# A change to a kernel

A Trainium2 kernel in Tile. Each change is traced through the code before it is run; then its result is given, and at the end why.

## The inputs

From the reference program:

~~~python
D_MODEL = 1024
BATCH = 1
SEQ = 1024
DEPTH = 1
NSA_HEADS = 8
NSA_GROUPS = 2
NSA_HPG = NSA_HEADS // NSA_GROUPS
NSA_DH = 64
CMP_STRIDE = 16
CMP_LEN = 2 * CMP_STRIDE
CMP_HIDDEN = 128
SEL_BLOCK = 64
SEL_TOPK = 16
WINDOW = 512
NSA_QBLOCK = 64
FORCE_BONUS = 1e4
RET_HEADS = 8
RET_DK = 64
RET_DV = 64
RET_CHUNK = 128
ROPE_BASE = 10000.0
D_FF = 2816
EPS = 1e-6
NEG = -1e30
NSA_QW = NSA_HEADS * NSA_DH
NSA_KVW = NSA_GROUPS * NSA_DH
RET_QW = RET_HEADS * RET_DK
RET_VW = RET_HEADS * RET_DV
IN_WIDTHS = [NSA_QW, NSA_KVW, NSA_KVW, NSA_KVW, NSA_KVW, NSA_KVW, NSA_KVW, 3 * NSA_HEADS,
             RET_QW, RET_QW, RET_VW, RET_VW, D_MODEL, D_MODEL]
IN_W = sum(IN_WIDTHS)
kernel_name = "hybrid_nsa_retention_macaron_adaln"
_drawn_inputs = setup_inputs
def setup_inputs(seed: int = 0) -> dict:
    key = jax.random.key(seed)
    ks = jax.random.split(key, 26)
    f32 = jnp.float32
    L, D = DEPTH, D_MODEL
    def nrm(k, shape, s):
        return jax.random.normal(k, shape, f32) * s
    return {
        "x": nrm(ks[0], (BATCH, SEQ, D), 1.0),
        "c": nrm(ks[1], (BATCH, D), 1.0),
        "ada_w": nrm(ks[2], (L, D, 9 * D), D ** -0.5),
        "ada_b": nrm(ks[3], (L, 9 * D), 0.01),
        "norm1_w": 1.0 + nrm(ks[4], (L, D), 0.02),
        "ffn1_w_in": nrm(ks[5], (L, D, 2 * D_FF), D ** -0.5),
        "ffn1_w_out": nrm(ks[6], (L, D_FF, D), D_FF ** -0.5),
        "norm2_w": 1.0 + nrm(ks[7], (L, D), 0.02),
        "w_in": nrm(ks[8], (L, D, IN_W), D ** -0.5),
        "cmp_k_pe": nrm(ks[9], (L, CMP_LEN, NSA_DH), 0.1),
        "cmp_k_w1": nrm(ks[10], (L, CMP_LEN * NSA_DH, CMP_HIDDEN), (CMP_LEN * NSA_DH) ** -0.5),
        "cmp_k_w2": nrm(ks[11], (L, CMP_HIDDEN, NSA_DH), CMP_HIDDEN ** -0.5),
        "cmp_v_pe": nrm(ks[12], (L, CMP_LEN, NSA_DH), 0.1),
        "cmp_v_w1": nrm(ks[13], (L, CMP_LEN * NSA_DH, CMP_HIDDEN), (CMP_LEN * NSA_DH) ** -0.5),
        "cmp_v_w2": nrm(ks[14], (L, CMP_HIDDEN, NSA_DH), CMP_HIDDEN ** -0.5),
        "ret_norm_w": 1.0 + nrm(ks[15], (L, RET_VW), 0.02),
        "w_nsa_up": nrm(ks[16], (L, NSA_QW, D), NSA_QW ** -0.5),
        "w_ret_up": nrm(ks[17], (L, RET_VW, D), RET_VW ** -0.5),
        "w_out": nrm(ks[18], (L, D, D), D ** -0.5),
        "norm3_w": 1.0 + nrm(ks[19], (L, D), 0.02),
        "ffn2_w_in": nrm(ks[20], (L, D, 2 * D_FF), D ** -0.5),
        "ffn2_w_out": nrm(ks[21], (L, D_FF, D), D_FF ** -0.5),
        "final_norm_w": 1.0 + nrm(ks[22], (D,), 0.02),
    }
def setup_inputs(seed=0):
    import zlib
    import numpy as np
    out = dict(_drawn_inputs(seed))
    spreads = {}
    factors = {'ada_b': 4.023,
     'norm1_w': 6.464,
     'norm2_w': 5.112,
     'cmp_k_pe': 75.323,
     'cmp_v_pe': 43.816,
     'ret_norm_w': 25.144,
     'norm3_w': 23.668,
     'final_norm_w': 22.243}
    for name, (base, spread) in spreads.items():
        noise = np.random.default_rng([zlib.crc32(name.encode()), seed]).standard_normal(out[name].shape)
        drawn = base * np.exp(spread * noise) if base else spread * noise
        out[name] = __import__('jax').numpy.asarray(drawn.astype(out[name].dtype))
    for name, factor in factors.items():
        out[name] = (out[name] * factor).astype(out[name].dtype)
    return out
~~~

## The kernel

This version passes the check below. Parts that the changes do not touch are left out, as marked.

~~~python
import itertools
import math
from contextlib import ExitStack
import numpy as np
import concourse.bass as bass
import concourse.tile as tile
from concourse import mybir
F32 = mybir.dt.float32
F32R = mybir.dt.float32r
AF = mybir.ActivationFunctionType
ALU = mybir.AluOpType
AX = mybir.AxisListType
PSUM = bass.MemoryType.PSUM
DRAM = bass.MemoryType.DRAM
P = 128
T = 1024
D = 1024
KD = D // P
NT = T // P
H2 = 512
F = 2816
NF = F // P
EPS = 1e-6
LAG = 500
REG1 = 4
WF = (4, 4)
WM = (3, 3)
LB = 2
RB = 2
FN = "po"
PG = (9, 8, 0)
MN = 0
BW = 6
BP = 5
RI = 1
RG = 2
RK = 2
XC = 5
W0 = 4
KS = 1
W1 = 1
# ... lines 42 to 47 stand in the diff
PREF = ("raw", "u0h", "u0l", "u1h", "u1l")
REG2 = 2
NS = 3
HP = None
TD = 1
PD = 1
SUBP = 1
PN = 0
PB = ((0, 1), (1, 1), (0, 2), (1, 2), (0, 0), (1, 0))
NL = 2
LATE = 3
FILL = ((6, 5, 4), (6, 5, 3, 2, 1, 0), (6, 5, 4, 3, 2, 1), (7, 6, 5, 4, 3))
SL = 300
PL = 1
X1, X2 = 2, 4
NPT = 3
def drain(*gens):
    for g in gens:
        for _ in g:
            pass
def weave(main, fill, n):
    done = 0
    for i, _ in enumerate(main, 1):
        while done < i * n:
            next(fill, None)
            done += 1
def f32(ap):
    return ap.bitcast(F32)
class Layer:
    def __init__(self, ctx, tc, ins, out):
        self.ctx, self.tc, self.nc, self.I, self.out = ctx, tc, tc.nc, ins, out
    def setup(self):
        nc, I = self.nc, self.I
        const = self.ctx.enter_context(self.tc.tile_pool(name="const", bufs=1))
        self.const = const
        self.ident = const.tile([P, P], F32, name="ident")
        nc.sync.dma_start(self.ident, I["k_ident"])
        self.ones = const.tile([P, P], F32, name="ones")
        nc.vector.memset(self.ones, 1.0)
        self.eps = const.tile([P, 1], F32, name="eps")
        nc.vector.memset(self.eps, EPS)
        self.junk = const.tile([P, 1], F32, name="junk")
        self.cols = const.tile([P, 104], F32, name="cols")
        self.silu_c = const.tile([P, KD], F32, name="silu_c")
        self.mod = const.tile([P, 72], F32, name="mod")
        self.ab = const.tile([P, 9, KD], F32, name="ab")
    def columns(self, pool, ps):
        nc, I = self.nc, self.I
        rows = pool.tile([P, P], F32, name="ada_acc", bufs=1)
        nc.scalar.dma_start(rows[80:88, :], I["c"].rearrange("o (j p) -> (o j) p", p=P))
        nc.scalar.dma_start(rows[0:72, :], I["ada_b"].rearrange("o (j p) -> (o j) p", p=P))
        nc.scalar.dma_start(rows[72:80, :], I["norm1_w"].rearrange("o (j p) -> (o j) p", p=P))
        pt = ps.tile([P, H2], F32, name="po")
        nc.tensor.transpose(pt[:, :88], rows[:88, :], self.ident[:88, :88])
        nc.vector.tensor_copy(self.cols[:, :88], pt[:, :88])
        nc.scalar.activation(self.silu_c, self.cols[:, 80:88], AF.Silu)
    def more_columns(self, ps):
        nc = self.nc
        rows = self.tmp.tile([P, P], F32, name="t1", bufs=2)
        for i, n in enumerate(("norm2_w", "norm3_w")):
            nc.sync.dma_start(rows[8 * i:8 * i + 8, :], self.I[n].rearrange("o (j p) -> (o j) p", p=P))
        pt = ps.tile([P, H2], F32, name="po")
        nc.tensor.transpose(pt[:, :16], rows[:16, :], self.ident[:16, :16])
        nc.vector.tensor_copy(self.cols[:, 80:96], pt[:, :16])
    def scale_pair(self, e, pool, ps):
        nc = self.nc
        w = pool.tile([P, KD, 2 * P], F32, name="fw", bufs=4)
        aw = self.I["ada_w"][0].rearrange("(k p) n -> p k n", p=P)
        nc.sync.dma_start(w, aw[:, :, D + 2 * e * P:D + 2 * (e + 1) * P])
        yield
        acc = self.tmp.tile([P, 2 * P], F32, name="t2", bufs=2)
        for k in range(KD):
            s = self.silu_c[:, k:k + 1]
            if k == 0:
                nc.vector.tensor_scalar(acc, w[:, k, :], s, None, op0=ALU.mult)
            else:
                nc.vector.scalar_tensor_tensor(acc, w[:, k, :], s, acc, op0=ALU.mult, op1=ALU.add)
        pm = ps.tile([P, H2], F32, name="pm")
        for i in range(2):
            nc.tensor.matmul(pm[:, i:i + 1], acc[:, i * P:(i + 1) * P], self.ones[:, 0:1], start=True, stop=True)
        m = self.mod[:, 8 + 2 * e:10 + 2 * e]
        nc.vector.tensor_add(m, pm[:, 0:2], self.cols[:, 8 + 2 * e:10 + 2 * e])
        nc.vector.scalar_tensor_tensor(self.ab[:, 1, 2 * e:2 * e + 2], m, 1.0, self.cols[:, 72 + 2 * e:74 + 2 * e],
                                       op0=ALU.add, op1=ALU.mult)
    def shift(self, pool):
        nc = self.nc
        acc = None
        for k in range(0, KD, 2):
            w = pool.tile([P, 2, D], F32, name="fw", bufs=4)
            nc.sync.dma_start(w, self.I["ada_w"][0].rearrange("(k p) n -> p k n", p=P)[:, k:k + 2, 0:D])
# ... lines 138 to 140 left out
            if acc is not None:
                (nc.vector if k == KD - 2 else nc.gpsimd).tensor_add(a, a, acc)
            acc = a
        return acc
    def ada(self, j, pool, ps):
        nc = self.nc
        acc = pool.tile([P, D], F32, name="ada_acc", bufs=1)
        for k in range(KD):
            w = self.W.tile([P, D], F32, name="raw", bufs=self.wr)
            nc.sync.dma_start(w, self.I["ada_w"][0, k * P:(k + 1) * P, j * D:(j + 1) * D])
            s = self.silu_c[:, k:k + 1]
            if k == 0:
                nc.vector.tensor_scalar(acc, w, s, None, op0=ALU.mult)
            else:
                nc.vector.scalar_tensor_tensor(acc, w, s, acc, op0=ALU.mult, op1=ALU.add)
        m = pool.tile([P, KD], F32, name="ada_m", bufs=2)
        for g in range(2):
            pm = ps.tile([P, 4, P], F32, name="po")
            for i in range(4):
                nc.tensor.transpose(pm[:, i, :], acc[:, (4 * g + i) * P:(4 * g + i + 1) * P], self.ident)
            nc.vector.tensor_reduce(m[:, 4 * g:4 * g + 4], pm, axis=AX.X, op=ALU.add)
        self.ada_end(j, m)
    def ada_end(self, j, pm):
# ... lines 164 to 167 left out
        if kind == 1:
            nc.vector.scalar_tensor_tensor(self.ab[:, j, :], m, 1.0, self.cols[:, 72 + 8 * i:80 + 8 * i],
                                           op0=ALU.add, op1=ALU.mult)
        elif kind == 2:
            nc.vector.tensor_scalar(self.ab[:, j, :], m, 1.0 if i == 1 else 0.5, None, op0=ALU.mult)
    def load_x(self, pool, ps, hf, state, xb, junk):
# ... lines 174 to 177 left out
        for t in range(4 * hf, 4 * hf + 4):
            x = xb[:, t - 4 * hf, :]
            nc.sync.dma_start(x, self.I["x"][0, t * P:(t + 1) * P, :])
# ... lines 181 to 190 left out
    def squares(self, d, hf, pool, state):
        nc = self.nc
        h = self.hT[d][:, hf * H2:(hf + 1) * H2]
        if hf not in state:
# ... lines 195 to 227 left out
    def norm_u(self, i, hf, u, d, bc, shift=True, pool_lo=2):
        nc = self.nc
        s = slice(hf * H2, (hf + 1) * H2)
        a = self.ab[:, 3 * i + 1, d:d + 1]
        uh, ul = u[hf][0][:, d, :], u[hf][1][:, d, :]
        t = self.tmp.tile([P, H2], F32, name="tn", bufs=2)
        nc.vector.scalar_tensor_tensor(t, self.hT[d][:, s], a, bc, op0=ALU.mult, op1=ALU.mult)
# ... lines 235 to 258 left out
    def weights(self, src, shape):
        raw = self.W.tile(shape, F32, name="raw", bufs=self.wr)
        i = self.nc.sync.dma_start(raw, src)
# ... lines 262 to 273 left out
    def combine(self, u, pool, us, first):
        nc = self.nc
        T2, T3, T4 = [tuple(pool.tile([P, 4, H2], F32R, name="t%d%s" % (i, x)) for x in "hl") for i in (2, 3, 4)]
# ... lines 277 to 300 left out
    def wset(self, src, ca, cb, pool):
        nc = self.nc
        raw = []
        for c in (ca, cb):
            raw.append(self.W.tile([P, KD, P], F32, name="raw", bufs=self.wr))
            nc.sync.dma_start(raw[-1], src[:, :, c:c + P])
# ... lines 307 to 314 left out
        a1, a2 = put(a)
# ... lines 316 to 322 left out
        s1, s2 = put(s)
        s3, s4 = put(r)
        b2, = put(b[:, 4:8])
        return a1, a2, s4, b2, s1, s2, s3
    def wset_n(self, src, ca, cb, pool):
        nc = self.nc
        n = 2 * P
        def load(r, c):
            t = self.W.tile([P, 4, n], F32, name="raw", bufs=self.wr)
            nc.sync.dma_start(t, src[:, 4 * r:4 * r + 4, c:c + n])
# ... lines 333 to 339 left out
        b1, b2, a1, a2 = load(0, cb), load(1, cb), load(0, ca), load(1, ca)
        s1, s2 = [pool.tile([P, 4, n], F32, name="S", bufs=2) for _ in range(2)]
        ws = {1: put(a1), 2: put(a2)}
        nc.gpsimd.tensor_add(s1, b1, b2)
        nc.gpsimd.tensor_sub(s2, s1, a1)
        ws[6] = put(s2)
        nc.gpsimd.tensor_sub(b1, a1, b1)
        ws[7] = put(b1)
        ws[4] = put(b2)
        ws[5] = put(s1)
        nc.gpsimd.tensor_sub(s2, a2, s2)
# ... lines 351 to 388 left out
    def set_t(self, src, ca, cb, us, pool, sink):
        ws = self.wset(src, ca, cb, pool)
# ... lines 391 to 395 left out
    def set_n(self, src, ca, cb, us, pool, sink):
        ws = self.wset_n(src, ca, cb, pool)
# ... lines 398 to 411 left out
    def hidden(self, src, f, us, pool):
        nc = self.nc
        last = []
        def sink(n, hf, t):
# ... lines 416 to 425 left out
            nc.sync.dma_start(self.d_g[f, :, hf * H2:(hf + 1) * H2], g)
        drain(self.set_t(src, f * P, F + f * P, us, pool, sink))
    def ffn(self, i, w_in, w_out, u, state, reg, first=None, norms=(), then=iter(()), side=()):
# ... lines 429 to 433 left out
        def gated(pp, hf, f, bias=None):
# ... lines 435 to 441 left out
            nc.sync.dma_start(self.d_g[f, :, hf * H2:(hf + 1) * H2], sa)
# ... lines 443 to 456 left out
        def seven():
            for d in range(KD):
                nc.sync.dma_start(self.d_h[d], self.hT[d])
            self.c_h.close()
            pool = self.pool(c_s, "seven%d" % i, "right")
            us = []
            comb = self.combine(u, pool, us, pool)
            next(comb)
            return pool, us, comb
        fs = range(2)
        if first is not None:
            next(first)
            ws = []
            for f in fs:
                ws.append(load(f))
                next(first)
            pps = [self.psA.tile([P, 2, H2], F32, name="s") for f in fs]
            pps = [[pp[:, x, :] for x in range(2)] for pp in pps]
            blocks(first, pps, ws)
            next(first)
            p1 = [self.psO.tile([P, H2], F32, name="po") for x in range(2)]
            for p, w in zip(p1, ws[0]):
                self.mm_u(p, w, u, 1)
            bhl = next(first)
            hp = self.tc.high_priority()
            hp.__enter__()
            pb = self.psO.tile([P, 4, P], F32, name="po")
            for x, w in enumerate(ws[0] + ws[1]):
                for q in range(2):
                    for k in range(KD):
                        nc.tensor.matmul(pb[0:2, x, :], bhl[:, k, :], w[q][:, k, :],
                                         start=q == 0 and k == 0, stop=q == 1 and k == KD - 1)
            rows = self.tmp.tile([P, 4, P], F32, name="t1", bufs=2)
            nc.scalar.copy(rows[0:2], pb[0:2])
            for x in range(4):
                nc.tensor.transpose(pb[:, x, 0:2], rows[0:2, x, :], self.ident[:2, :2])
            bias = self.normp.tile([P, 4], F32, name="bias")
            nc.vector.tensor_reduce(bias, pb[:, :, 0:2], axis=AX.X, op=ALU.add)
            hp.__exit__(None, None, None)
            p2 = [self.psO.tile([P, H2], F32, name="po")]
            self.mm_u(p2[0], ws[1][0], u, 1)
            for x, (f, pp) in enumerate(zip(fs, pps)):
                gated(pp, 0, f, bias[:, 2 * x:2 * x + 2])
            gated(p1, 1, 0, bias[:, 0:2])
            p2.append(self.psO.tile([P, H2], F32, name="po"))
            self.mm_u(p2[1], ws[1][1], u, 1)
            gated(p2, 1, 1, bias[:, 2:4])
            drain(first)
            pool, us, comb = seven()
        else:
            self.sub = nc.gpsimd
            ws = [load(f) for f in fs]
            self.sub = nc.vector
            pps = [[self.psO.tile([P, H2], F32, name="po") for x in range(2)] for f in fs]
            blocks(norms[0], pps, ws)
            drain(*norms)
            pool, us, comb = seven()
            for pp, f in zip(pps, fs):
                gated(pp, 0, f)
            for wab, f in zip(ws, fs):
                plain(wab, 1, f)
        for f in range(2, reg):
            wab = load(f)
            for hf in range(2):
                plain(wab, hf, f)
        drain(comb)
        for f in range(reg, NF):
            self.hidden(wi, f, us, pool)
            if side and (f - reg) % 2 == SD:
                side.pop(0)()
        c_s.close()
        self.open_h("hT_%d" % i)
        c_a = ExitStack()
        pool = self.pool(c_a, "acc%d" % i, "right")
        acc = {q: pool.tile([P, 4, H2], F32, name="acc%d" % q) for q in (1, 6, 7, 5)}
        acc = {q: [a[:, d, :] for d in range(4)] for q, a in acc.items()}
        slots = []
        for x in SLOTS:
            if x == "raw":
                t = self.W.tile([P, 2, H2], F32, name=x, bufs=self.wr)
# ... lines 537 to 545 stand in the diff
            prs.append([(o + k, o + m + k) for k in range(m)])
            o += 2 * m
        chunks = prs
        have = have or {}
        todo = []
        for c, prs in enumerate(chunks):
            groups = [("a1", "b11"), ("a2", "b21"), ("b1", "b2", "s1", "b12"), ("b22",)]
            if c == len(chunks) - 1:
                groups.append(groups.pop(1))
            for names in groups:
# ... lines 556 to 573 stand in the diff
                key, src = todo.pop(0)
                if key == "h":
                    d, hf = src
                    nc.sync.dma_start(self.hT[d][:, hf * H2:(hf + 1) * H2], self.d_h[d, :, hf * H2:(hf + 1) * H2])
                    continue
                if key in have:
                    continue
                take(key)
                if src is not None:
                    nc.sync.dma_start(have[key][1], src)
        def take(key):
            x = 0
            if key[0] == len(chunks) - 1:
                late = key[2] in ("a2", "b22")
                x = min(range(len(free)), key=lambda x: (free[x][0].startswith("u0") == late, x))
            have[key] = free.pop(x)
        unit, done = [0], []
        def ops(c, k, q):
            g = lambda n: have[c, k, n][1]
            drop = lambda n: free.append(have.pop((c, k, n)))
            ren = lambda a, b: have.__setitem__((c, k, b), have.pop((c, k, a)))
            pool = nc.gpsimd
            if q == 5:
                pool.tensor_add(g("s1"), g("b1"), g("b2"))
                pool.tensor_sub(g("b11"), g("b12"), g("b11"))
                ren("b11", "t1")
            elif q == 7:
                pool.tensor_sub(g("b1"), g("a1"), g("b1"))
                ren("b1", "s3")
                pool.tensor_sub(g("b12"), g("b22"), g("b12"))
                ren("b12", "t3")
            elif q == 6:
                pool.tensor_sub(g("s1"), g("s1"), g("a1"))
                ren("s1", "s2")
                pool.tensor_sub(g("t1"), g("b22"), g("t1"))
                ren("t1", "t2")
                drop("a1")
            n = {1: ("a1", "b11"), 2: ("a2", "b21"), 3: ("s4", "b22"), 4: ("b2", "t4"), 5: ("s1", "t1"),
                 6: ("s2", "t2"), 7: ("s3", "t3")}[q]
            w = self.W.tile([P, 2, 2, H2], F32R, name="wp", bufs=self.wb)
            u = unit[0]
            unit[0] += 1
            res = []
            for x in range(2):
                nc.scalar.copy(w[:, x, 0], g(n[x]))
                eng = pool if u % SPN == SPN - 1 and x == 0 else nc.vector
                eng.tensor_sub(w[:, x, 1], g(n[x]), f32(w[:, x, 0]))
                res.append((w[:, x, 0], w[:, x, 1]))
            done.append((c, k, q))
            if q in (2, 6) and (c, k, 8 - q) in done:
                pool.tensor_sub(g("b21"), g("b21"), g("t2"))
                ren("b21", "t4")
                pool.tensor_sub(g("a2"), g("a2"), g("s2"))
                ren("a2", "s4")
                drop("s2")
                drop("t2")
            if q in (3, 4, 7):
                for x in n:
                    drop(x)
            return res
        def res(r, hf, d, x, end=False):
            self.residual(i, 4 * r + d, hf, x)
            if end:
                self.squares(4 * r + d, hf, self.normp, state)
        def post(q, d, p, c, last):
            A = {x: acc[x][d] for x in acc}
            if q in (2, 3, 4):
                res(q == 4, q == 3, d, p, last)
                return
            if q == 6 and last:
                res(1, 0, d, p)
                nc.scalar.copy(A[1], p)
                return
            if c == 0:
                nc.scalar.copy(A[q], p)
            else:
                nc.vector.tensor_add(A[q], A[q], p)
            if not last:
                return
# ... lines 653 to 657 left out
            elif q == 7:
# ... lines 659 to 662 left out
        def second(d):
            A = {x: acc[x][d] for x in acc}
# ... lines 665 to 669 left out
        for c, prs in enumerate(chunks):
            last = c == len(chunks) - 1
            m = len(prs)
            for j, q in enumerate((1, 5, 7, 6, 2, 4, 3) if last else (1, 2, 5, 7, 6, 4, 3)):
                if (len(chunks) - 1 - c + j) % 2 == 0:
# ... lines 675 to 682 left out
                if q == 3 and last and m <= self.wb:
                    xs = [ops(c, k, q) for k in range(m)]
                    for d in range(4):
# ... lines 686 to 688 left out
                        next(then, None)
                        next(then, None)
# ... lines 691 to 701 left out
                if last and q == 4:
                    next(then, None)
                    for d in range(4, KD):
                        self.squares(d, 1, self.normp, state)
                elif last and q == 6:
                    for d in range(4):
                        second(d)
    def residual(self, i, d, hf, po):
        h = self.hT[d][:, hf * H2:(hf + 1) * H2]
        self.nc.vector.scalar_tensor_tensor(h, po, self.ab[:, 3 * i + 2, d:d + 1], h, op0=ALU.mult, op1=ALU.add)
# ... lines 712 to 744 left out
    def compress(self, keep, pool):
# ... lines 746 to 750 left out
        for b, n in enumerate("kv"):
            kst = pool.tile([P, 2, T], F32, name="kst", bufs=1)
            src = self.d_c[b].rearrange("(g d) t -> d g t", g=2)
            nc.sync.dma_start(kst[0:64], src)
            nc.sync.dma_start(kst[64:128, :, 0:T - 1], src[:, :, 1:T])
            w1 = pool.tile([P, 16, P], F32, name="w1", bufs=2)
            nc.sync.dma_start(w1, self.I["cmp_%s_w1" % n][0].rearrange("(o p) n -> p o n", p=P))
            w2 = pool.tile([P, 64], F32, name="w2", bufs=2)
            nc.sync.dma_start(w2, self.I["cmp_%s_w2" % n][0])
            pe = pool.tile([16, P], F32, name="pe", bufs=1)
            nc.sync.dma_start(pe, self.I["cmp_%s_pe" % n][0].rearrange("(o s) d -> o (s d)", s=2))
# ... lines 762 to 765 left out
            acc = pool.tile([P, P], F32, name="pea", bufs=1)
            nc.vector.tensor_scalar(acc, w1[:, 0, :], peT[:, 0:1], None, op0=ALU.mult)
            for o in range(1, 16):
                nc.vector.scalar_tensor_tensor(acc, w1[:, o, :], peT[:, o:o + 1], acc, op0=ALU.mult, op1=ALU.add)
            pb = self.psR.tile([P, H2], F32, name="pt")
            nc.tensor.matmul(pb[:, 0:1], acc, self.ones[:, 0:1], start=True, stop=True)
# ... lines 772 to 801 left out
    def ret_core(self, r, pool):
        nc, I = self.nc, self.I
        rc = {}
        for n, shape, src in (("dec", [P, 2, 2, P], I["k_dec"][:, 2 * r:2 * r + 2]), ("qdec", [P, 2, P], I["k_qdec"][:, 2 * r:2 * r + 2]),
                              ("kdec", [P, 4], I["k_kdec"][:, 4 * r:4 * r + 4]), ("cdec", [P, 2], I["k_cdec"][:, 2 * r:2 * r + 2])):
            rc[n] = pool.tile(shape, F32, name="rc_" + n)
            nc.sync.dma_start(rc[n], src)
        state = pool.tile([P, 2, 64], F32, name="state", bufs=2)
        xs = []
        for c in range(NT):
# ... lines 812 to 816 left out
            nc.sync.dma_start(cs, I["k_cs"][c])
# ... lines 818 to 854 left out
                new = pool.tile([P, 2, 64], F32, name="state", bufs=2)
# ... lines 856 to 910 left out
        for hf in range(2):
# ... lines 912 to 918 left out
    def keys(self, pool):
# ... lines 920 to 922 left out
        for b in range(2):
            src = self.d_k[b].rearrange("(g d) t -> d g t", g=2)
            for hf in range(2):
                s = slice(hf * H2, (hf + 1) * H2)
                a = self.stage()
                for r in range(2):
                    nc.sync.dma_start(a[64 * r:64 * r + 64], src[:, :, s])
# ... lines 930 to 935 left out
    def values(self, pool, stage):
        nc = self.nc
        self.V2 = []
        for x, n in enumerate("hl"):
# ... lines 940 to 947 left out
    def queries(self, p, pool, stage):
        nc = self.nc
        src = self.d_q[p].rearrange("(j d) t -> d j t", j=2)
        Q = self.Q[p] = pool.tile([P, 2, T], F32R, name="t3" + "hl"[p % 2])
        lr = slice(64, 128) if p < 2 else slice(0, 64)
        for hf in (1, 0):
            s = slice(hf * H2, (hf + 1) * H2)
            a = stage()
            for r in range(2):
                nc.sync.dma_start(a[64 * r:64 * r + 64], src[:, :, s])
            nc.scalar.copy(Q[:, :, s], a)
            nc.vector.tensor_sub(Q[lr, :, s], a[lr], f32(Q[lr, :, s]))
    def scores(self, ps, h, b, i, k0, kn, off):
# ... lines 961 to 965 left out
        while a < off + kn:
# ... lines 967 to 972 left out
    def attention(self, pool, sp, stage, psS, psT, psO, fill):
        nc = self.nc
        room = [self.big.tile([P, 4, T], F32, name="u0" + x) for x in "hl"]
        room = [t[:, k, :] for t in room for k in range(4)]
        mk = {}
        for n, w in (("mw", 6 * P), ("mc", H2)):
            mk[n] = sp.tile([P, w], F32, name="S", bufs=2)
            nc.sync.dma_start(mk[n], self.I["k_" + n])
        for p in range(4):
            g = p // 2
            for i in range(NT - 1, -1, -1):
                if p and p < 3 and i == 7:
                    self.queries(p + 1, sp, stage)
                elif i in FILL[p]:
# ... lines 987 to 1065 left out
                        nc.gpsimd.tensor_copy(hi, pf[:, :n])
                        nc.gpsimd.tensor_sub(lo, pf[:, :n], f32(hi))
                    else:
                        nc.scalar.copy(hi, pt[:, :n])
                        nc.vector.tensor_sub(lo, pt[:, :n], f32(hi))
                    for bi, ((b, kt), o, _) in enumerate(grp):
                        first = gi == 0 and bi == 0
                        last = gi == len(groups) - 1 and bi == len(grp) - 1
                        for m, x in enumerate((hi, lo)):
                            if b == 2:
                                for j in range(2):
                                    nc.tensor.matmul(ot[:, j * P:(j + 1) * P], self.v2c[:, j, g, :], x[:, o:o + P],
                                                     start=False, stop=False)
                            else:
                                nc.tensor.matmul(ot, self.V2[kt // 4][:, kt % 4, b, g, :], x[:, o:o + 2 * P],
                                                 start=first and m == 0, stop=last and m == 1)
                if i % 4 == 3:
                    o32 = self.tmp.tile([P, H2], F32, name="t1", bufs=2)
                th = self.tmp.tile([64, 2 * P], F32, name="t2", bufs=2)
                nc.scalar.copy(th, ot[64:128, :])
                for j in range(2):
                    nc.vector.tensor_add(o32[64 * j:64 * j + 64, (i % 4) * P:(i % 4 + 1) * P],
                                         ot[0:64, j * P:(j + 1) * P], th[:, j * P:(j + 1) * P])
                if i % 4 == 0:
                    e = slice(i * P, (i + 4) * P)
                    if p < 3:
                        nc.sync.dma_start(self.d_on[p, :, e], o32)
                        continue
                    if i:
                        drain(fill)
                        onsa = [self.big.tile([P, 4, T], F32R, name="u0" + x) for x in "hl"]
                    nc.scalar.copy(onsa[0][:, p, e], o32)
                    nc.vector.tensor_sub(onsa[1][:, p, e], o32, f32(onsa[0][:, p, e]))
        return onsa
    def load_split(self, src, o, k, a):
        nc = self.nc
        nc.sync.dma_start(a, src)
        nc.scalar.copy(o[0][:, k, :], a)
        nc.gpsimd.tensor_sub(o[1][:, k, :], a, f32(o[0][:, k, :]))
    def ret_up(self, sp, stage, ps):
        nc = self.nc
        o = [self.big.tile([P, 4, T], F32R, name="u1" + x) for x in "hl"]
        for k in range(4):
            self.load_split(self.d_ret[k], o, k, stage().rearrange("p a b -> p (a b)"))
            yield
        wr = self.I["w_ret_up"][0].rearrange("(k p) n -> p k n", p=P)
        for d0 in range(0, KD, 2):
            w = sp.tile([P, 2, 2, 4, P], F32R, name="t4l")
            for x in range(2):
                raw = self.tmp.tile([P, 4, P], F32, name="tn", bufs=2)
                nc.sync.dma_start(raw, wr[:, :, (d0 + x) * P:(d0 + x + 1) * P])
                nc.scalar.copy(w[:, x, 0], raw)
                nc.gpsimd.tensor_sub(w[:, x, 1], raw, f32(w[:, x, 0]))
            for x in range(2):
                for hf in range(2):
                    s = slice(hf * H2, (hf + 1) * H2)
                    po = ps.tile([P, H2], F32, name=FN)
                    with self.tc.high_priority(-LAG):
                        self.mm3(po, [((w[:, x, 0, k, :], w[:, x, 1, k, :]), (o[0][:, k, s], o[1][:, k, s])) for k in range(4)])
                    a = self.tmp.tile([P, H2], F32, name="tg", bufs=2)
                    nc.sync.dma_start(a, self.d_gab[KD + d0 + x, :, s])
                    nc.vector.tensor_mul(a, a, po)
                    nc.sync.dma_start(self.d_gab[KD + d0 + x, :, s], a)
                    yield
    def merge(self, onsa, mix, pool):
        nc = self.nc
        wn = self.I["w_nsa_up"][0].rearrange("(k p) n -> p k n", p=P)
        for d in range(KD):
            w = self.weights(wn[:, :, d * P:(d + 1) * P], [P, 4, P])
            for hf in range(2):
                s = slice(hf * H2, (hf + 1) * H2)
                a = self.tmp.tile([P, H2], F32, name="tn", bufs=2)
                nc.sync.dma_start(a, self.d_gab[d, :, s])
                b = pool.tile([P, H2], F32, name="ga", bufs=2)
                nc.sync.dma_start(b, self.d_gab[KD + d, :, s])
                po = self.psO.tile([P, H2], F32, name="po")
# ... lines 1142 to 1155 stand in the diff
        nc.sync.dma_start(w, self.I["final_norm_w"].partition_broadcast(P))
        for hf in range(2):
            r = self.rstd_cols(hf, pool, self.psA.tile([P, 2, H2], F32, name="s")[:, 0, :], state)
            for j in range(4):
                t = 4 * hf + j
                o = pool.tile([P, D], F32, name="raw", bufs=self.wr)
                for g in range(2):
                    p = ps.tile([P, 4, P], F32, name="po")
                    for i in range(4):
                        nc.tensor.transpose(p[:, i, :], self.hT[4 * g + i][:, t * P:(t + 1) * P], self.ident)
                    e = slice(g * H2, (g + 1) * H2)
                    nc.vector.scalar_tensor_tensor(o[:, e], p.rearrange("p a b -> p (a b)"), r[:, j:j + 1], w[:, e],
                                                   op0=ALU.mult, op1=ALU.mult)
                nc.sync.dma_start(self.out[0, t * P:(t + 1) * P, :], o)
    def run(self, stage=9):
        tc = self.tc
        self.setup()
        state = {}
        nc = self.nc
        self.w_in = self.I["w_in"][0].rearrange("(k p) n -> p k n", p=P)
        def pool(ctx, name, side="left"):
            return ctx.enter_context(tc.tile_pool(name=name, bufs=1, side=side, reuse_waits="tile"))
        def psum(ctx, name, bufs):
            return ctx.enter_context(tc.tile_pool(name=name, bufs=bufs, space=PSUM, reuse_waits="tile"))
        self.pool = pool
        ctx = self.ctx
        dram = ctx.enter_context(tc.tile_pool(name="spill", bufs=1, space=DRAM))
        self.d_h = dram.tile([KD, P, T], F32, name="d_h")
        self.d_gab = dram.tile([2 * KD, P, T], F32, name="d_gab")
        self.d_ret = dram.tile([4, P, T], F32, name="d_ret")
        self.d_on = dram.tile([3, P, T], F32, name="d_on")
        self.d_c = dram.tile([2, P, T], F32, name="d_c")
        self.d_k = dram.tile([2, P, T], F32, name="d_k")
        self.d_q = dram.tile([4, P, T], F32, name="d_q")
        self.d_va = dram.tile([NT, P, 256], F32, name="d_va")
        self.d_rn = dram.tile([2, 2, NT, P, 512], F32, name="d_rn")
        self.d_g = dram.tile([NF, P, T], F32, name="d_g")
        self.sub = nc.vector
        self.after = None
        self.lag = 0
        self.hp = HP
        self.tmp = pool(ctx, "tmp")
        big = self.big = pool(ctx, "big")
        def half(hf):
            return tuple(big.tile([P, KD, H2], F32R, name="u%d%s" % (hf, x)) for x in "hl")
        self.half = half
        c_ps = ExitStack()
        def open_psum():
            self.psA = psum(c_ps, "psA", 2)
            self.psO = psum(c_ps, "psO", 4)
        self.psA = psum(c_ps, "psA", 2)
        self.open_W("W1", *WF)
        u = []
        c_f, c_m = ExitStack(), ExitStack()
        self.normp = pool(c_m, "norm1", "right")
        def open_h(name):
            self.c_h = ExitStack()
            self.hAll = pool(self.c_h, name, "right").tile([P, KD, T], F32, name="hT")
            self.hT = [self.hAll[:, d, :] for d in range(KD)]
        self.open_h = open_h
        open_h("hT")
        work = pool(c_f, "ada", "right")
        def first():
            c1 = ExitStack()
            ps = psum(c1, "ps0", 1)
            po = psum(c1, "ps1", 2)
            self.columns(self.normp, po)
            self.sub = nc.gpsimd
            pairs = [self.scale_pair(e, work, ps) for e in range(4)]
            xb = [big.tile([P, 4, D], F32, name="u1%s" % x) for x in "hl"]
            x0 = self.load_x(self.normp, po, 0, state, xb[0], self.hAll[:, 0:2, H2:])
            x1 = self.load_x(self.normp, po, 1, state, xb[1],
                             xb[0][:, 0, :].rearrange("p (a b) -> p a b", a=2))
            next(x0)
            next(pairs[0])
# ... lines 1231 to 1259 left out
            acc = self.shift(work)
            bhl = self.normp.tile([P, KD, 2], F32R, name="bhl")
            with tc.high_priority():
                pm = self.psO.tile([P, H2], F32, name="po")
                for i in range(KD):
                    nc.tensor.matmul(pm[:, i:i + 1], acc[:, i * P:(i + 1) * P], self.ones[:, 0:1], start=True, stop=True)
# ... lines 1266 to 1275 left out
        u1 = []
        then = self.norm(1, 0, u1, self.normp, state)
        self.ffn(0, self.I["ffn1_w_in"], self.I["ffn1_w_out"], u, state, REG1, first(),
                 then=then if stage != 1 else iter(()), side=side)
# ... lines 1280 to 1287 left out
        def open_mixer():
            for d in range(KD):
                nc.sync.dma_start(self.d_h[d], self.hT[d])
# ... lines 1291 to 1294 left out
            nc.sync.dma_start(self.valid, self.I["k_valid"])
            return
            yield
        u = u1
        norm = self.norm(1, 1, u1, self.normp, state)
# ... lines 1300 to 1302 left out
        gen = self.first_proj(u, (then, second()))
        next(gen)
        c_t = ExitStack()
        sp = pool(c_n, "sevenm", "right")
        us = []
        comb = self.combine(u, sp, us, pool(c_t, "sevenf", "right"))
        next(comb)
        drain(gen)
        for b in range(2):
            self.plain_t(512 + b * P, u, self.d_c[b])
        drain(comb)
        c_t.close()
        c_ps.close()
        self.psO = psum(c_ps, "psM", 3)
        self.psR = psum(c_ps, "psR", 1)
        def to(dst):
            def sink(n, hf, t):
                nc.sync.dma_start(dst[n][:, hf * H2:(hf + 1) * H2], t)
            return sink
        def to_gate(d):
            def sink(n, hf, t):
                nc.scalar.activation(t, t, AF.Sigmoid)
                nc.sync.dma_start(self.d_gab[d + (KD if n == "b" else 0), :, hf * H2:(hf + 1) * H2], t)
            return sink
        def to_ret(r, kind):
            if kind == 0:
                w = sp.tile([P, 256], F32, name="rw", bufs=1)
                nc.sync.dma_start(w, self.I["ret_norm_w"][0, 256 * r:256 * r + 256].partition_broadcast(P))
            def sink(n, t0, t):
                if kind == 0 and n == "b":
                    nc.scalar.activation(t, t, AF.Silu)
                    nc.gpsimd.tensor_mul(t, t, w[:, None, :].to_broadcast([P, 2, 256]))
                o = 256 if n == "b" else 0
                nc.sync.dma_start(self.d_rn[r, kind, t0:t0 + 2, :, o:o + 256].rearrange("t p c -> p t c"), t)
            return sink
        def sets_ret(r):
            c = 256 * r
            yield from self.set_n(self.w_in, 2328 + c, 2840 + c, us, sp, to_ret(r, 0))
            yield from self.set_n(self.w_in, 1304 + c, 1816 + c, us, sp, to_ret(r, 1))
        def sets():
            yield from self.set_t(self.w_in, 768, 1024, us, sp, to({"a": self.d_k[0], "b": self.d_k[1]}))
            for p in (0, 2):
                yield from self.set_t(self.w_in, p * P, (p + 1) * P, us, sp, to({"a": self.d_q[p], "b": self.d_q[p + 1]}))
            for d in range(KD):
                if d == KD - KS:
                    yield "late"
                yield from self.set_t(self.w_in, 3352 + d * P, 4376 + d * P, us, sp, to_gate(d))
        drain(sets_ret(0))
        more = sets_ret(1)
        fill = itertools.chain(more, sets())
        for r in range(2):
            with ExitStack() as c1:
                weave(self.ret_core(r, pool(c1, "ret", "right")), fill, W1)
            drain(more)
        with ExitStack() as c1:
            weave(self.compress(self.keep, pool(c1, "cmp", "right")), fill, W0)
        kv = pool(c_n, "kv", "right")
        for x in fill:
            if x == "late":
                break
        weave(self.keys(kv), fill, 2)
        drain(fill)
        c_ps.close()
        c_a = ExitStack()
        psT, psS, psO = psum(c_a, "psT", NPT), psum(c_a, "psS", NS), psum(c_a, "psOT", 1)
        psF = psum(c_a, "psF", 1) if FN == "po" else psT if FN == "pt" else psS
        self.Q = {}
        self.queries(0, sp, self.stage)
        self.values(sp, self.stage)
        self.c_w.close()
        def stage():
            return sp.tile([P, 2, H2], F32, name="t4h")
        att = pool(c_a, "att")
        self.queries(1, sp, stage)
        onsa = self.attention(att, sp, stage, psS, psT, psO, self.ret_up(sp, stage, psF))
        c_a.close()
# ... lines 1379 to 1384 stand in the diff
        mp = pool(c_x, "mix", "right")
        mix = [mp.tile([P, KD, H2], F32, name="mix%d" % hf) for hf in range(2)]
        with ExitStack() as c1:
            self.merge(onsa, mix, pool(c1, "gab", "right"))
# ... lines 1389 to 1395 stand in the diff
                c.close()
            return
        norms = (then, self.norm(2, 1, u, self.normp, dict(state)))
        state = {}
        c_x.close()
        self.ffn(2, self.I["ffn2_w_in"], self.I["ffn2_w_out"], u, state, REG2, norms=norms)
        self.finish(self.W, self.psO, state)
        for c in (self.c_h, c_m, self.c_w, c_ps):
            c.close()
_INS = ["x", "c", "ada_w", "ada_b", "norm1_w", "ffn1_w_in", "ffn1_w_out", "norm2_w", "w_in",
        "cmp_k_pe", "cmp_k_w1", "cmp_k_w2", "cmp_v_pe", "cmp_v_w1", "cmp_v_w2", "ret_norm_w",
        "w_nsa_up", "w_ret_up", "w_out", "norm3_w", "ffn2_w_in", "ffn2_w_out", "final_norm_w"]
def constants():
    f = np.float32
    p = np.arange(P)
    pos = np.arange(T, dtype=f)
    inv = f(10000.0) ** (-np.arange(32, dtype=f) / f(32))
    ang = pos[:, None] * inv[None, :]
    cos, sin = np.cos(ang).astype(f), np.sin(ang).astype(f)
    tok = lambda a: np.ascontiguousarray(a.reshape(NT, P, -1).transpose(1, 0, 2))
    lg = np.log(1.0 - 2.0 ** (-5.0 - np.arange(8, dtype=np.float64)))
    dec = np.where(p[None, :] >= p[:, None], np.exp(-lg[:, None, None] * (p[:, None] + 1.0)), 0.0) / 8
    head = lambda pr: 2 * pr + (p // 64)
    qdec = np.stack([np.exp(lg[head(j)][:, None] * (p[None, :] + 1.0)) for j in range(4)], 1)
    kdec = np.exp(lg[None, :] * (127.0 - p[:, None])) / 8
    cdec = np.stack([np.exp(lg[head(j)] * 128.0) for j in range(4)], 1)
    neg = f(-1e30)
    tri = np.where(p[None, :] <= p[:, None], f(0), neg)
    far = np.where(p[None, :] > p[:, None], f(0), neg)
    z = np.zeros((P, P), f)
    n = np.arange(64)
    t = np.arange(T)
    mc = np.where((16 * n[None, :] + 31 <= t[:, None]) & (n[None, :] < 63), f(0), neg)
    return {
        "k_ident": np.eye(P, dtype=f),
        "k_cs": np.stack([cos, cos, -sin, sin], 1).reshape(NT, P, 2, 64),
        "k_dec": np.ascontiguousarray(dec.reshape(2, 2, 2, P, P).transpose(3, 0, 2, 1, 4)).reshape(P, 4, 2, P).astype(f), "k_qdec": qdec.astype(f),
        "k_kdec": kdec.astype(f), "k_cdec": cdec.astype(f),
        "k_mw": np.concatenate([far, z, z, z, z, tri], 1).astype(f),
        "k_mc": tok(mc.astype(f)).reshape(P, H2), "k_valid": (p >= 31).astype(f)[:, None],
    }
def kernel(**inputs):
    import concourse.bacc as bacc
    from concourse.bass_utils import run_bass_kernel_spmd
    nc = bacc.Bacc("TRN2", target_bir_lowering=False, num_devices=1)
    arrays = {n: np.ascontiguousarray(inputs[n]) for n in _INS}
    arrays.update(constants())
    args = {n: nc.dram_tensor(n, a.shape, mybir.dt.from_np(a.dtype), kind="ExternalInput").ap()
            for n, a in arrays.items()}
    out = nc.dram_tensor("out_0_dram", (1, T, D), F32, kind="ExternalOutput").ap()
    with tile.TileContext(nc, schedule_with_timeline_sim=True) as tc, ExitStack() as ctx:
        Layer(ctx, tc, args, out).run()
    r = run_bass_kernel_spmd(nc, [arrays], core_ids=[0])
    return r.results[0]["out_0_dram"]
~~~

## The check

Each version is built for the chip and then run in the instruction-level simulator with its race detector on. The run must end, and the outputs must be finite and agree with the reference within bounds. A version can fail by a data race, a semaphore race, a deadlock, NaN or inf, wrong values, a read of memory that it has not written, or a refusal by the build. The simulator fills memory that was never written with NaN and refuses most reads of bytes that still belong to an earlier tile. Tile gives a tile its slot at its first write; tiles of one tag take their slots in the order in which the code first writes them, while other ready work may be reordered; a deadlock over slots is found when the kernel is built.

## Change 1, to the kernel above

~~~diff
--- before.py
+++ after.py
@@ -42,6 +42,7 @@
 SD = 1
 CH = (4, 3, 4)
 SPN = 4
+H1 = "b1"
 HQ = (6, 4)
 SQ = 4
 SLOTS = ("u0h", "u0l", "raw", "raw", "raw", "raw", "u1h", "u1l")
@@ -537,9 +538,9 @@
             else:
                 t = self.big.tile([P, KD, H2], F32, name=x)
             slots += [(x, t[:, k, :]) for k in range(2 if x == "raw" else KD)]
-        self.out_seven(i, CH, lambda f: w_out[0, f * P:(f + 1) * P, :], lambda f: self.d_g[f], slots, acc, True, state, then)
+        self.out_seven(i, CH, lambda f: w_out[0, f * P:(f + 1) * P, :], lambda f: self.d_g[f], slots, acc, state, then)
         c_a.close()
-    def out_seven(self, i, chunks, wsrc, gsrc, free, acc, load_h, state, then, have=None):
+    def out_seven(self, i, chunks, wsrc, gsrc, free, acc, state, then, have=None):
         nc = self.nc
         o, prs = 0, []
         for m in chunks:
@@ -556,18 +557,15 @@
                 for k, (f1, f2) in enumerate(prs):
                     for n in names:
                         f = f2 if n in ("a2", "b2", "b21", "b22") else f1
-                        if n == "s1":
+                        if n == "s1" or (c, k, n) in have:
                             src = None
-                        elif len(n) == 2:
-                            e = 0 if n[0] == "a" else 1
-                            src = wsrc(f)[:, e * H2:(e + 1) * H2]
                         else:
-                            e = int(n[2]) - 1
-                            src = gsrc(f)[:, e * H2:(e + 1) * H2] if (c, k, n) not in have else None
+                            e = int(n[2]) - 1 if len(n) == 3 else n[0] == "b"
+                            src = (gsrc if len(n) == 3 else wsrc)(f)[:, e * H2:(e + 1) * H2]
                         todo.append(((c, k, n), src))
-                if load_h and c == 0 and names[0] == "a2":
+                if c == 0 and names[0] == H1:
                     todo += [("h", (d, 0)) for d in range(4)]
-            if load_h and c == 0:
+            if c == 0:
                 todo += [("h", (d, 0)) for d in range(4, 8)] + [("h", (d, 1)) for d in range(8)]
         def fetch():
             while todo and free:
@@ -1142,14 +1140,24 @@
                 self.mm3(po, [((w[0][:, k, :], w[1][:, k, :]), (onsa[0][:, k, s], onsa[1][:, k, s])) for k in range(4)])
                 nc.vector.tensor_mul(a, a, po)
                 nc.gpsimd.tensor_add(mix[hf][:, d, :], a, b)
-            self.tc.keep_in_program_order(nc.sync.dma_start(self.hT[d], self.d_h[d]))
-    def project_out(self, mix, state, then):
-        places = [self.big.tile([P, KD, H2], F32, name=n) for n in ("u1h", "u1l", "u0h", "u0l")]
+    def load_out(self):
+        have = {}
+        places = [self.big.tile([P, KD, H2], F32, name="u1" + x) for x in "hl"]
+        for e in range(2):
+            for f in range(KD):
+                w = places[e][:, f, :]
+                self.nc.sync.dma_start(w, self.I["w_out"][0, f * P:(f + 1) * P, e * H2:(e + 1) * H2])
+                have[0, f % 4, "ab"[e] + "12"[f // 4]] = ("u1", w)
+        return have
+    def project_out(self, mix, have, state, then):
+        places = [self.big.tile([P, KD, H2], F32, name="u0" + x) for x in "hl"]
         places = [[t[:, k, :] for k in range(KD)] for t in places]
-        free = [("u1", t) for p in places[:2] for t in p] + [("u0", t) for t in places[2][:4]]
-        acc = {5: places[2][4:], 1: places[3][:4], 7: places[3][4:]}
-        have = {(0, k % 4, "b%d%d" % (k // 4 + 1, hf + 1)): ("mix", mix[hf][:, k, :]) for k in range(KD) for hf in range(2)}
-        self.out_seven(1, (4,), lambda f: self.I["w_out"][0, f * P:(f + 1) * P, :], None, free, acc, False, state, then, have)
+        free = [("u0", t) for t in places[0][:4]]
+        acc = {5: places[0][4:], 1: places[1][:4], 7: places[1][4:]}
+        for k in range(KD):
+            for hf in range(2):
+                have[0, k % 4, "b%d%d" % (k // 4 + 1, hf + 1)] = ("mix", mix[hf][:, k, :])
+        self.out_seven(1, (4,), None, None, free, acc, state, then, have)
     def finish(self, pool, ps, state):
         nc = self.nc
         w = pool.tile([P, D], F32, name="raw", bufs=self.wr)
@@ -1379,6 +1387,7 @@
         c_n.close()
         self.open_W("W3", *WF)
         open_psum()
+        have = self.load_out()
         c_x, c_m = ExitStack(), ExitStack()
         self.normp = pool(c_m, "norm2", "right")
         open_h("hT2")
@@ -1389,7 +1398,7 @@
         state = {}
         u = []
         then = self.norm(2, 0, u, self.normp, state) if stage != 2 else iter(())
-        self.project_out(mix, state, then)
+        self.project_out(mix, have, state, then)
         if stage == 2:
             self.finish(self.W, self.psO, state)
             for c in (c_x, self.c_h, c_m, self.c_w, c_ps):
~~~

### Trace

1. The diff, in order.
- A new constant `H1 = "b1"`.
- `out_seven` loses `load_h`; the FFN call drops its `True`.
- The list of fetches tests `(c, k, n) in have` for every name. The `("h", ...)` loads of `hT` now go in on every call, the first four after the group whose first name is `H1`.
- `merge` loses its per-`d` load of `self.hT[d]` from `self.d_h[d]`.
- `load_out` is new: 16 DMAs of `w_out` into tags `u1h` and `u1l`.
- `project_out` takes `have`, leaves four free slots (`u0h[:4]`), and passes `None` for both source functions.
- `run` calls `load_out` after `open_psum()`.

2. Index check of `load_out`. For f=0, e=0 the key is (0,0,"a1"); for f=3, e=1 it is (0,3,"b1"); for f=4, e=0 it is (0,0,"a2"); for f=7, e=1 it is (0,3,"b2"). With `chunks` (4,) the pairs are (0,4),(1,5),(2,6),(3,7). So "a1" and "b1" want f1=k, while "a2" and "b2" want f2=4+k, with column half 0 for a and 1 for b. All 16 agree. Each slice is [128, 512] fp32 on both sides.

3. Do the `None` sources get called? The names are a1, b11, b1, b2, s1, b12, b22, a2. All but s1 are in `have`: sixteen from `load_out`, sixteen from `mix`. The test `n == "s1" or (c, k, n) in have` gives `src = None` before either function is called. Closed.

4. Who holds `u1h` and `u1l` when `load_out` writes? The previous holder is `o` in `ret_up`, read by `mm3`. `attention` executes `drain(fill)` before it takes the final `onsa`, so every reader of `o` is emitted earlier, and Tile makes the new DMA writes wait for the release. `onsa` sits in `u0h` and `u0l`, which `load_out` leaves alone. `project_out` takes the `u0` tags after `merge` has emitted its reads. No cycle shows: the releases come from earlier instructions.

5. The FFN with the moved position. Slots are 4×8 in the u tags plus four `raw` of two, 40 in all. Chunk 0 has m=4. Groups a1/b11, a2/b21 and b1/b2/s1/b12 take 8, 8 and 16, making 32, and 8 stay free. The four h loads follow, then b22 takes 4 (36), then the other twelve h loads. The first `fetch` reaches every h entry with a free slot left. The non-last order is 1, 2, 5, ..., and q=2 is the first printed user of `hT`, through `res`. The later place is harmless here.

6. The same list in `project_out`. Chunk 0 is also the last, so `groups.append(groups.pop(1))` yields a1/b11; b1/b2/s1/b12; b22; a2. `todo` holds 8 entries for the first group, 16 for the second, then h (0..3, 0), then b22, a2, and the remaining twelve h.

7. Does one `fetch` get through to the h entries? The loop is `while todo and free`. The a1 and b11 entries are popped and skipped by `if key in have`. For k=0: b1, b2 skipped, s1 takes a slot (3 free), b12 skipped. For k=1, 2 the count falls to 2, then 1. For k=3 s1 takes the last slot, and the loop stops with b12 of k=3 and every h entry still queued. An h entry needs no slot, but the loop condition denies it one anyway.

8. When does `free` refill? `drop` is called in `ops` at q=6 (`drop("a1")`), at the second of q=2 and 6, and at `q in (3, 4, 7)`. The order is 1, 5, 7, 6, 2, 4, 3. For q=1 `ops` only copies and subtracts. For q=5 it writes s1, updates b11 and renames it. Neither drops. The first refill is in q=7's `ops`, which drops s3 and t3. Therefore no call of `fetch`, wherever it stands, can emit a write of `hT` before q=7's first operands are built.

9. In the version before, `merge` wrote all eight `hT[d]` before `project_out`. That load is gone, and `open_h("hT2")` makes a new tile, so the first writer of `hT` is the delayed h DMA. A `residual` emitted earlier would both read and write unwritten bytes: `scalar_tensor_tensor(h, po, ..., h, ...)`.

10. Is a residual emitted before q=7? The branch bodies after `if not last: return` are left out, so the exact call cannot be seen. What is printed constrains them. At q=1, c=0, `nc.scalar.copy(A[q], p)` stores product 1. At last q=6, `nc.scalar.copy(A[1], p)` overwrites it. Output block (0,0) gets its q=2 product by `res(0, 0, d, p, last)` with the closing squares, so product 1 must reach that block in the post of q=1, 5 or 7. Another branch precedes `elif q == 7`, and the code adds some products to `hT` as soon as they exist: q=6 does `res(1, 0, d, p)` at once. A residual of product 1 in q=1's post fits that form, and it would meet `hT` with no writer yet.

11. The alternative: if product 1 is held in `A[1]` until q=7's post, the drops have happened, and a `fetch` between those `ops` and the post would emit the h loads first. The printed lines do not rule this out.

12. Remaining places. The s1 slots in `u0h[:4]` become s2 and are dropped in the second of q=6 and q=2, before `next(then, None)` at q=4, so the `u0` release precedes the norm. `acc` for 5, 1 and 7 keeps the same `u0` parts. The in-place GpSimd work on "u1" and "mix" slices is all SBUF, which GpSimd may access. PSUM use is unchanged.

13. Forecast. The index, source and slot questions close. What stays open is that the h loads cannot be emitted until q=7 has dropped slots, while product 1 must be folded in by then, most likely at q=1. In that case the first `residual` reads `hT2` bytes with no earlier write, on every schedule, because the order is fixed in the code. If product 1 waits for q=7, the version passes.

Verdict before the run: it reads memory that it has not written, or goes out of bounds (chance of passing: 38 in 100).

### Result

The version read memory that it had not written, or went out of bounds.

~~~text
RuntimeError: Attempt to read data for sbuf tensor hT_14712 (id: 1664) accessed memory that's potentially conflicting with
  - t3l_12531 (line 949, 
~~~

## Trying a fix

Steps 7 to 10 found this: `hT_14712` (id 1664) is the `hT2` tile with its h loads still queued, likely read by a `residual`. `t3l_12531`, line 949, is the earlier tile on those bytes; the message ends there. Entries needing no slot must pass an empty `free`.

~~~diff
--- before.py
+++ after.py
@@ -569,5 +569,5 @@
                 todo += [("h", (d, 0)) for d in range(4, 8)] + [("h", (d, 1)) for d in range(8)]
         def fetch():
-            while todo and free:
+            while todo and (free or todo[0][0] == "h" or todo[0][0] in have):
                 key, src = todo.pop(0)
                 if key == "h":
~~~

In `project_out` four `s1` entries use the four slots; every other key is in `have`, so the first `fetch` now issues all sixteen h loads, before q=1 if `fetch` stands there, as its operands in the FFN require. The FFN has 36 of 40 slots taken at that point, so its order stays. No space is added. The risk left is a hidden fault in the schedule, since the loads no longer carry `keep_in_program_order`. Chance of passing: 85 in 100.

The patched version passed the check.

The run confirms that letting entries that need no slot pass an empty `free` brings the h loads out in time; the "must" in the try is too strong, since another order of the queue would do it too. The patched version was not run on a chip. The patch cures the fault: the loads precede the reader again. It keeps the whole change. Where `fetch` stands was inferred from left-out lines. In the FFN, 36 slots are taken only after b22; the first four h loads come at 32. Queueing all h entries before the first group would also mend it.

## Why change 1 failed

The rule is in the check: most reads of bytes that still belong to an earlier tile are refused. Before the change, the DMA in `merge` wrote each `hT[d]` ahead of `project_out` and protected the read.

If the reader is a `residual`, a chip would be harmed too: the update would use old query bytes as h, and a later load would overwrite the result. That is not run.

The trace in hindsight. Steps 3 and 6 leave out b21: there are nine names, and the last group is a2/b21, so eight keys follow b22 before the twelve h entries; the counts of sixteen and sixteen in step 3 are right, and the forecast does not hang on the slip. Steps 7 and 8 decided it, and step 9 names the removed load as the earlier protection.

The reader at q=1, which step 10 finds fitting and step 13 calls "most likely", rests on left-out lines; the result confirms a read before the write but not which product reads first. Step 13's "If product 1 waits for q=7, the version passes" also hangs on unseen `fetch` calls: the printed `res(1, 0, d, p)` at q=6 needs its loads too. The result settles the doubt left in step 11: the loads did come too late. The patched version passed, so no second fault was hidden behind the first in this check.

To carry over. When a load moves from its own place into a queue gated by free slots, run the queue with the smallest slot count of any caller, and check that each moved load comes out before its first reader, even if it needs no slot itself.
